# A change to a kernel

A Trainium2 kernel in Tile. Each change is traced through the code before it is run; then its result is given, and at the end why.

## The inputs

From the reference program:

~~~python
D_MODEL = 1024
BATCH = 1
SEQ = 1024
DEPTH = 1
DEC_BATCH = 1
DEC_SEQ = 2048
PAST_LEN = 128
D_MIX = D_MODEL
D_SSM = D_MIX // 2
D_ATTN = D_MIX - D_SSM
SSM_GROUP = 16
N_SSM_GROUPS = D_SSM // SSM_GROUP
SSM_STATE = 64
HEAD_DIM = 64
N_HEADS = D_ATTN // HEAD_DIM
N_KV_HEADS = 2
GQA_GROUP = N_HEADS // N_KV_HEADS
WINDOW = 128
BLOCK = 128
N_BUCKETS = 32
MAX_DISTANCE = 128
RMS_EPS = 1e-6
NEG_INF = -1e30
STEP_MIN = 0.001
STEP_MAX = 0.1
D_IN_PROJ = 2 * D_SSM + D_ATTN + 2 * N_KV_HEADS * HEAD_DIM + D_ATTN
SPLITS = (D_SSM, 2 * D_SSM, 2 * D_SSM + D_ATTN,
          2 * D_SSM + D_ATTN + N_KV_HEADS * HEAD_DIM,
          2 * D_SSM + D_ATTN + 2 * N_KV_HEADS * HEAD_DIM)
kernel_name = "hymba_s5_window_gqa_encoder"
_first_inputs = setup_inputs
_narrow_inputs = setup_inputs
~~~

The reference program's inputs, by name, type and shape:

~~~text
x_prompt: float32 [1, 1024, 1024]
x_sample: float32 [1, 2048, 1024]
norm_w: float32 [1, 1024]
w_in: float32 [1, 1024, 2304]
lam_re: float32 [1, 2, 32, 64]
lam_im: float32 [1, 2, 32, 64]
log_step: float32 [1, 2, 32]
b_re: float32 [1, 2, 32, 64, 16]
b_im: float32 [1, 2, 32, 64, 16]
c_re: float32 [1, 2, 32, 16, 64]
c_im: float32 [1, 2, 32, 16, 64]
d_skip: float32 [1, 32, 16]
w_glu: float32 [1, 512, 512]
b_glu: float32 [1, 512]
ssm_norm_w: float32 [1, 512]
sink: float32 [1, 8]
attn_norm_w: float32 [1, 512]
w_out: float32 [1, 1024, 1024]
rel_bias: float32 [32, 8]
final_norm_w: float32 [1024]
~~~

## The kernel

This version passes the check below. Parts that the changes do not touch are left out, as marked.

~~~python
import math
from contextlib import ExitStack
import numpy as np
import concourse.bass as bass
import concourse.tile as tile
from concourse import mybir
from concourse._compat import with_exitstack
F32 = mybir.dt.float32
F32R = mybir.dt.float32r
BF16 = mybir.dt.bfloat16
I32 = mybir.dt.int32
AF = mybir.ActivationFunctionType
ALU = mybir.AluOpType
PSUM = bass.MemoryType.PSUM
DRAM = bass.MemoryType.DRAM
P = 128
SEQS = (1024, 2048)
NTOK = sum(SEQS)
DM = 1024
KM = DM // P
HALF = 512
NH = 8
HD = 64
NG = 32
NDG = 64
GH = 16
T = 8
UNIT = 1024
NU = NTOK // UNIT
UC = UNIT // T
CH = 256
NBLK = NTOK // P
EPS = 1e-6
NEG = -1e30
COL_U, COL_Z, COL_Q, COL_V = 0, 512, 1024, 1664
QK = 640
VZ = 640
def f32(t):
    return t.bitcast(F32)
# ... lines 40 to 42 left out
def hymba_layer_kernel(ctx, tc, x, xt, w_in, nw, lre, lim, lstep, bre, bim, cre, cim, dsk, w_glu, bglu,
                       snw, anw, sink, w_out, relb, fnw, ident_d, flip_d, onehot, out):
    nc = tc.nc
    V, A, G, TE = nc.vector, nc.scalar, nc.gpsimd, nc.tensor
    def pool(name, bufs=1, side=None, space=None):
        kw = {"reuse_waits": "tile"}
        if space is DRAM:
            kw = {}
        if space is not None:
            kw["space"] = space
        if side is not None:
            kw["side"] = side
        return tc.tile_pool(name=name, bufs=bufs, **kw)
    def load(dst, src):
        nc.sync.dma_start(out=dst, in_=src)
    def store(dst, src):
# ... lines 59 to 71 stand in the diff
    csc = dp.tile([P, NDG, P], F32, name="csc")
    msc = dp.tile([P, NG, P], F32, name="msc")
    bvsc = dp.tile([NH, 512], F32, name="bvsc")
    ident = cp.tile([P, P], F32, name="ident")
    load(ident, ident_d)
    nw_sb = cp.tile([P, KM], F32, name="nw_sb")
    load(nw_sb, nw)
    nwq_sb = cp.tile([P, KM], F32, name="nwq_sb")
    V.tensor_scalar_mul(nwq_sb, nw_sb, 0.125)
    ones = cp.tile([P, 1], F32, name="ones")
    V.memset(ones, 1.0)
    ssq = cp.tile([P, NBLK], F32, name="ssq")
    rstd = cp.tile([P, NBLK], F32, name="rstd")
    ssq_s = cp.tile([P, NBLK], F32, name="ssq_s")
    rs_s = cp.tile([P, NBLK], F32, name="rs_s")
    sq_s = cp.tile([P, NBLK], F32, name="sq_s")
# ... lines 88 to 92 left out
    nsgn = cp.tile([P, 1], F32, name="nsgn")
    V.memset(nsgn[0:64], 1.0)
    V.memset(nsgn[64:128], -1.0)
    rsp = ctx.enter_context(pool("rsp", bufs=2))
    def rsqrt(eng, dst, src, n, scale, sq=None):
        v = rsp.tile([P, n], F32, tag=f"rv{n}", name="rv")
        eng.tensor_scalar(out=v, in0=src, scalar1=scale, scalar2=EPS, op0=ALU.mult, op1=ALU.add)
        yi = rsp.tile([P, n], I32, tag=f"ry{n}", name="ry")
        eng.tensor_scalar(out=yi, in0=v.bitcast(I32), scalar1=-0.5, scalar2=1597463007.0,
# ... lines 102 to 127 stand in the diff
        TE.matmul(ps, lhsT=wh, rhs=xl, start=False, stop=False)
        TE.matmul(ps, lhsT=wl, rhs=xh, start=False, stop=last)
    def ssm_prep(prep, prep2, pps):
        cnt = [0]
        def sm(n=NDG, dt=F32, p=prep2):
            cnt[0] += 1
            return p.tile([P, n], dt, tag=f"s{cnt[0]}", name=f"s{cnt[0]}")
        def tt(o, a, b, op):
            V.tensor_tensor(out=o, in0=a, in1=b, op=op)
        def ts(o, a, s1, op0, s2=None, op1=None):
            if op1 is None:
# ... lines 139 to 142 left out
        for h in range(2):
            load(lr[64 * h:64 * h + 64], lre)
            load(li[64 * h:64 * h + 64], lim)
        load(dt, lstep.partition_broadcast(P) if len(lstep.shape) == 1 else
             bass.AP(tensor=lstep.tensor, offset=lstep.offset, ap=[[0, P], [1, NDG]]))
        MAGIC = 12582912.0
        def exp_(o, xin):
            xc, n, r, p, h, e1, e2 = sm(), sm(), sm(), sm(), sm(), sm(dt=I32), sm(dt=I32)
            ts(xc, xin, -174.0, ALU.max, 174.0, ALU.min)
            ts(n, xc, 1.4426950408889634, ALU.mult, MAGIC, ALU.add)
# ... lines 153 to 168 left out
        mag, th = sm(), sm()
# ... lines 170 to 178 left out
        for cc in (c1, c2, c3):
# ... lines 180 to 182 left out
        A.activation(out=sn, in_=th, func=AF.Sin)
# ... lines 184 to 186 left out
        A.activation(out=cs, in_=kk, func=AF.Sin)
# ... lines 188 to 193 left out
        nr, den, q1, q2, cr, ci, cis = sm(), sm(), sm(), sm(), sm(), sm(), sm()
# ... lines 195 to 198 left out
        V.reciprocal(out=den, in_=den)
# ... lines 200 to 219 left out
        V.tensor_copy(out=a_r, in_=pr[:, T])
# ... lines 221 to 226 left out
        G.tensor_copy(out=pbr[:, :, bw], in_=pr[:, :, bw])
# ... lines 228 to 256 left out
        NB = 8
        for dg0 in range(0, NDG, NB):
            slot = 1 if dg0 < NG else 0
            st = prep2.tile([P, NB, T, GH], F32, tag="bst", name="bst", bufs=2)
            s2 = prep2.tile([P, NB, T, GH], F32, tag="bst2", name="bst2", bufs=1)
            eng = V if dg0 % (4 * NB) else G
# ... lines 263 to 266 left out
                ps = pps.tile([P, 4, P], F32, tag="pp", name="pstr")
# ... lines 268 to 273 left out
    def ssm_prep_c(prep, prep3, pps, xb, pcr, pci):
# ... lines 275 to 283 left out
        V.tensor_tensor(out=dd, in0=ident[0:GH, 0:GH].unsqueeze(1).to_broadcast([GH, NG, GH]),
                        in1=ds_sb.unsqueeze(2).to_broadcast([GH, NG, GH]), op=ALU.mult)
        NB = 4
        W = T * GH
        for g0 in range(0, NG, NB):
            sts = []
            for d in range(2):
                st = prep3.tile([P, NB, T + 1, GH], F32, tag=f"cst{d}", name=f"cst{d}", bufs=2)
                s2 = prep3.tile([P, NB, T + 1, GH], F32, tag=f"cs2{d}", name=f"cs2{d}", bufs=1)
                eng = V if (g0 // NB) % 2 == 0 or d == 0 else G
                dg0 = d * NG + g0
                bp = lambda t: view(t, dg0, [[1, NB], [NDG, T + 1], [0, GH]])
                bx = lambda t: view(t, dg0 * GH, [[GH, NB], [0, T + 1], [1, GH]])
                eng.tensor_tensor(out=st, in0=bx(c1), in1=bp(pcr), op=ALU.mult)
                eng.tensor_tensor(out=s2, in0=bx(c2), in1=bp(pci), op=ALU.mult)
                eng.tensor_tensor(out=st, in0=st, in1=s2, op=ALU.add)
                o = 1 if d == 0 else 0
                store(csc[:, dg0:dg0 + NB], st[:, :, o:o + T].rearrange("p g t h -> p g (t h)"))
                sts.append(st)
            e = prep3.tile([GH, NB, 15 * GH], F32, tag="e", name="e", bufs=2)
            ps = [pps.tile([P, 4, P], F32, tag="pp", name=f"psk{d}") for d in range(2)]
            for i in range(NB):
                for d in range(2):
                    o = 0 if d == 0 else 1
                    TE.matmul(ps[d][0:GH, i], lhsT=xb[:, d * NG + g0 + i],
                              rhs=sts[d][:, i, o:o + T].rearrange("p t h -> p (t h)"), start=True, stop=True)
            V.tensor_tensor(out=e[:, :, W - GH:W], in0=ps[0][0:GH, :, 0:GH], in1=dd[:, g0:g0 + NB], op=ALU.add)
            V.tensor_tensor(out=e[:, :, W - GH:W], in0=ps[1][0:GH, :, W - GH:W], in1=e[:, :, W - GH:W], op=ALU.add)
            A.copy(out=e[:, :, W:], in_=ps[0][0:GH, :, GH:])
            A.copy(out=e[:, :, 0:W - GH], in_=ps[1][0:GH, :, 0:W - GH])
            for j in range(T):
                store(msc[GH * j:GH * j + GH, g0:g0 + NB], e[:, :, (T - 1 - j) * GH:(T - 1 - j) * GH + W])
# ... lines 316 to 324 stand in the diff
        V.memset(S[:, NG:NDG, nk:nk + 1], 0.0)
        NB = 4
        per = 512 // nk
        n = 0
        for g0 in range(0, NG, NB):
            u = load_u(up, units, g0, NB)
            for d in range(2):
                dg0 = d * NG + g0
# ... lines 333 to 339 stand in the diff
                    if n % 2:
                        V.tensor_copy(out=dst, in_=ps)
                    else:
                        A.copy(out=dst, in_=ps)
                    n += 1
    def scan(tp, S, nk):
        row = nk + 1
        def col(k, p0, p1):
            f = 1 + k
            b = NG * row + nk - 1 - k
            s = S[p0:p1]
            return view(s, f, [[b - f, 2], [row, NG]])
        v2 = lambda t: t.rearrange("p (d g) -> p d g", d=2)
        for k in range(1, nk):
            t1 = tp.tile([P, NDG], F32, tag="t1", name="t1", bufs=2)
            t2 = tp.tile([P, NDG], F32, tag="t2", name="t2", bufs=2)
            V.tensor_tensor(out=v2(t2[0:64]), in0=col(k - 1, 64, 128), in1=v2(a_i[64:128]), op=ALU.mult)
            V.tensor_tensor(out=v2(t2[64:128]), in0=col(k - 1, 0, 64), in1=v2(a_i[0:64]), op=ALU.mult)
            V.tensor_tensor(out=v2(t1), in0=col(k - 1, 0, P), in1=v2(a_r), op=ALU.mult)
            V.tensor_tensor(out=v2(t1), in0=v2(t1), in1=col(k, 0, P), op=ALU.add)
            V.tensor_tensor(out=col(k, 0, P), in0=v2(t1), in1=v2(t2), op=ALU.add)
    def c_map(up, pps, S, units, nk):
        NB = 4
        per = 512 // nk
        for g0 in range(0, NG, NB):
            u = load_u(up, units, g0, NB)
            m = up.tile([P, NB, P], F32, tag="m", name="m", bufs=2)
            load(m, msc[:, g0:g0 + NB])
            c = up.tile([P, 2, NB, P], F32, tag="c", name="c", bufs=2)
# ... lines 369 to 387 stand in the diff
    pps = p1.enter_context(pool("ps1", space=PSUM))
    wh = wp.tile([P, KM, 1024], F32R, name="w1h")
    wl = wp.tile([P, KM, 1024], F32R, name="w1l")
    usts = {}
    def rms_chunk(c):
        for b in (2 * c, 2 * c + 1):
            xr = wp.tile([P, DM], F32, tag="xtok", name="xtok", bufs=2)
            load(xr, x[b * P:(b + 1) * P])
            jk = wp.tile([P, DM], BF16, tag="jk", name="jk", bufs=1)
            A.activation(out=jk, in_=xr, func=AF.Square, accum_out=ssq[:, b:b + 1])
        rsqrt(G, rstd[:, 2 * c:2 * c + 2], ssq[:, 2 * c:2 * c + 2], 2, 1.0 / DM)
        ps = pps.tile([P, CH], F32, tag="pr", name="psr", bufs=1)
        for i in range(2):
            TE.matmul(ps[:, i * P:(i + 1) * P], lhsT=rstd[:, 2 * c + i:2 * c + i + 1].to_broadcast([P, P]),
                      rhs=ident, start=True, stop=True)
        rr = wp.tile([P, CH], F32, tag="rr", name="rr", bufs=2)
# ... lines 404 to 444 stand in the diff
    with pool("bm1", side=right) as up:
# ... lines 446 to 480 stand in the diff
        for ft in range(5):
            ps = pps.tile([P, CH], F32, tag="pj", name="psq", bufs=3)
            f = slice(ft * P, (ft + 1) * P)
            for k in range(KM):
                mm3(ps, qh[:, k, f], ql[:, k, f], hi[:, k], lo[:, k], k == 0, k == KM - 1)
# ... lines 486 to 493 stand in the diff
        for i in range(2):
            b = 2 * c + i
            tk = slice(i * P, (i + 1) * P)
            pv = [pps.tile([P, 320], F32, tag="pv", name="psv", bufs=4) for _ in range(2)]
            for k in range(KM):
                for xx, ww, st, sp_ in ((hi, vh, k == 0, False), (hi, vl, False, False), (lo, vh, False, k == KM - 1)):
                    for n in range(2):
                        TE.matmul(pv[n], lhsT=xx[:, k, tk], rhs=ww[:, k, n * 320:(n + 1) * 320], start=st, stop=sp_)
            vt = wp.tile([P, P], F32, tag="vt", name="vt", bufs=2)
            zt = wp.tile([P, HALF], F32, tag="zat", name="zat", bufs=2)
            rb = rstd[:, b:b + 1]
# ... lines 505 to 511 stand in the diff
    woh = p4c.tile([P, KM, DM], F32R, name="woh")
    wol = p4c.tile([P, KM, DM], F32R, name="wol")
    bias = p4c.tile([P, NH, 384], F32, name="bias")
    fn_sb = p4c.tile([P, DM], F32, name="fn_sb")
    sk = p4c.tile([P, NH], F32, name="sk")
    nsk = p4c.tile([P, NH], F32, name="nsk")
    def p4_consts(tp, pps):
        wsc = tp.tile([P, 8], F32, name="wsc")
        load(wsc[:, 0:4], snw)
        load(wsc[:, 4:8], anw)
        V.tensor_scalar_mul(wsc[:, 0:4], wsc[:, 0:4], 0.5)
        for k in range(KM):
            split_w(woh[:, k], wol[:, k], tp, w_out[k * P:(k + 1) * P], DM, wsc[:, k:k + 1])
        load(fn_sb, bass.AP(tensor=fnw.tensor, offset=fnw.offset, ap=[[0, P], [1, DM]]))
        load(sk, bass.AP(tensor=sink.tensor, offset=sink.offset, ap=[[0, P], [1, NH]]))
        V.tensor_scalar_mul(nsk, sk, -1.0)
        rb = tp.tile([33, NH], F32, name="rb")
        V.memset(rb, NEG)
        load(rb[0:32], relb)
        oh = tp.tile([33, 512], F32, name="oh")
# ... lines 532 to 538 stand in the diff
        store(bvsc, bv)
# ... lines 540 to 546 stand in the diff
        c_map(up, pps, S_s, [1, 2], 2 * UC)
    es_s.close()
    with pool("ps4", space=PSUM, bufs=2) as pps, pool("glu") as gp:
        wgh = gp.tile([P, 4, HALF], F32R, name="wgh")
        wgl = gp.tile([P, 4, HALF], F32R, name="wgl")
        for k in range(4):
            split_w(wgh[:, k], wgl[:, k], gp, w_glu[k * P:(k + 1) * P], HALF, 1.0)
        hb = gp.tile([P, 4], F32, name="hb")
        load(hb, bglu)
        V.tensor_scalar_mul(hb, hb, 0.5)
        with pool("p4ct") as tp:
            p4_consts(tp, pps)
        for un in range(NU):
# ... lines 560 to 566 stand in the diff
                glo = gp.tile([P, 4, 512], F32R, tag="glo", name="glo", bufs=2)
                cs = slice(64 * hf, 64 * hf + 64)
                gv = [gr[ft][:, :, cs].rearrange("p j c -> p c j") for ft in range(4)]
                nat = lambda t: t.rearrange("p (c j) -> p c j", j=T)
                for ft in range(4):
                    A.copy(out=nat(ghi[:, ft]), in_=gv[ft])
                    eng = G if ft % 2 else V
                    eng.tensor_tensor(out=nat(glo[:, ft]), in0=gv[ft], in1=nat(f32(ghi[:, ft])), op=ALU.subtract)
                sqs = []
                for ot in range(4):
                    ps = pps.tile([P, 512], F32, tag="pg", name="psg", bufs=3)
                    f = slice(ot * P, (ot + 1) * P)
                    for k in range(4):
                        mm3(ps, wgh[:, k, f], wgl[:, k, f], ghi[:, k], glo[:, k], k == 0, k == 3)
                    t = gp.tile([P, 512], F32, tag="gt", name="gt_", bufs=2)
                    A.activation(out=t, in_=ps, func=AF.Tanh, bias=hb[:, ot:ot + 1], scale=0.5)
                    V.scalar_tensor_tensor(out=nat(t), in0=nat(t), scalar=1.0, in1=gv[ot], op0=ALU.add, op1=ALU.mult)
                    sq = gp.tile([P, 512], F32, tag="gsq", name="gsq", bufs=5)
                    A.activation(out=sq, in_=t, func=AF.Square)
                    sqs.append(sq)
                    zt = gp.tile([P, 512], F32, tag="gz", name="gz", bufs=2)
                    load(zt, zssc[un][f, hf * 512:(hf + 1) * 512])
                    eng = V if ot % 2 else G
                    eng.tensor_tensor(out=zt, in0=t, in1=zt, op=ALU.mult)
                    store(yssc[un][f, hf * 512:(hf + 1) * 512], zt)
                pq = pps.tile([P, 4], F32, tag="pq", name="psq_", bufs=1)
                for i in range(4):
                    for ot in range(4):
                        TE.matmul(pq[:, i:i + 1], lhsT=sqs[ot][:, i * P:(i + 1) * P], rhs=ones,
                                  start=ot == 0, stop=ot == 3)
                b0 = un * 8 + hf * 4
                V.tensor_copy(out=ssq_s[:, b0:b0 + 4], in_=pq)
# ... lines 599 to 605 stand in the diff
        n = s // P
        for b in range(n):
# ... lines 608 to 613 stand in the diff
        m = (w1 - w0) * P
        tk = slice((s0 + w0) * P, (s0 + w1) * P)
        kt = p4.tile([P, 2, 2, (SB + 2) * P], F32R, tag="kt", name="kt", bufs=2)
# ... lines 617 to 736 stand in the diff
    large = 8 + sum((n >= t).astype(np.int64) for t in (12, 16, 23, 32, 46, 64, 91))
    bucket = np.where(rel > 0, 16, 0) + np.where(n < 8, n, large)
    bucket = np.where(n <= P, bucket, 32)
    return (bucket[None, :] == np.arange(33)[:, None]).astype(np.float32)
def layout(inp):
    a = {k: np.asarray(v) for k, v in inp.items()}
    x = np.concatenate([a["x_prompt"][0], a["x_sample"][0]], axis=0)
    dgp = lambda t: t[0].transpose(2, 0, 1).reshape(64, NDG)
# ... lines 745 to 755 stand in the diff
    import concourse.bacc as _bacc
    from concourse.bass_utils import run_bass_kernel_spmd as _run
    nc = _bacc.Bacc("TRN2", target_bir_lowering=False, num_devices=1)
    arrays, args = {}, []
    for i, a in enumerate(layout(inputs)):
        a = np.ascontiguousarray(a)
        arrays[f"in_{i}_dram"] = a
        args.append(nc.dram_tensor(f"in_{i}_dram", a.shape, mybir.dt.from_np(a.dtype), kind="ExternalInput").ap())
    args.append(nc.dram_tensor("out_0_dram", (NTOK, DM), F32, kind="ExternalOutput").ap())
# ... lines 765 to 769 left out
~~~

## The check

Each version is built for the chip and then run in the instruction-level simulator with its race detector on. The run must end, and the outputs must be finite and agree with the reference within bounds. A version can fail by a data race, a semaphore race, a deadlock, NaN or inf, wrong values, a read of memory that it has not written, or a refusal by the build. The simulator fills memory that was never written with NaN and refuses most reads of bytes that still belong to an earlier tile. Tile gives a tile its slot at its first write; tiles of one tag take their slots in the order in which the code first writes them, while other ready work may be reordered; a deadlock over slots is found when the kernel is built.

## Change 1, to the kernel above

~~~diff
--- before.py
+++ after.py
@@ -59,13 +59,13 @@
         nc.sync.dma_start(out=dst, in_=src)
     cp = ctx.enter_context(pool("const"))
     dp = ctx.enter_context(pool("scratch", space=DRAM))
-    usc = [dp.tile([T, NG, GH, UC], F32, name=f"usc{u}") for u in range(NU)]
-    gsc = [dp.tile([T, NG, GH, UC], F32, name=f"gsc{u}") for u in range(NU)]
+    usc = [dp.tile([T, GH, NG, UC], F32, name=f"usc{u}") for u in range(NU)]
+    gsc = [dp.tile([T, GH, NG, UC], F32, name=f"gsc{u}") for u in range(NU)]
     zssc = [dp.tile([HALF, UNIT], F32, name=f"zssc{u}") for u in range(NU)]
     yssc = [dp.tile([HALF, UNIT], F32, name=f"yssc{u}") for u in range(NU)]
     qkh = dp.tile([QK, NTOK], F32, name="qkh")
     qkl = dp.tile([QK, NTOK], F32, name="qkl")
-    vsc = dp.tile([NTOK, P], F32, name="vsc")
+    vsc = dp.tile([NTOK, 2 * P], F32, name="vsc")
     zasc = dp.tile([NTOK, HALF], F32, name="zasc")
     rrsc = dp.tile([P, NTOK], F32, name="rrsc")
     bsc = dp.tile([P, NDG, P], F32, name="bsc")
@@ -102,26 +102,35 @@
                           op0=ALU.mult, op1=ALU.add)
         y = yi.bitcast(F32)
         b = rsp.tile([P, n], F32, tag=f"rb{n}", name="rb")
-        for it in range(4):
-            eng.tensor_tensor(out=b, in0=y, in1=y, op=ALU.mult)
-            eng.tensor_tensor(out=b, in0=b, in1=v, op=ALU.mult)
+        for it in range(3):
+            if n == 1:
+                eng.tensor_scalar(out=b, in0=y, scalar1=y, scalar2=v, op0=ALU.mult, op1=ALU.mult)
+            else:
+                eng.tensor_tensor(out=b, in0=y, in1=y, op=ALU.mult)
+                eng.tensor_tensor(out=b, in0=b, in1=v, op=ALU.mult)
             eng.tensor_scalar(out=b, in0=b, scalar1=-0.5, scalar2=1.5, op0=ALU.mult, op1=ALU.add)
-            d = dst if it == 3 else y
+            d = dst if it == 2 else y
             eng.tensor_tensor(out=d, in0=y, in1=b, op=ALU.mult)
         if sq is not None:
             eng.tensor_tensor(out=sq, in0=dst, in1=v, op=ALU.mult)
-    def split_w(hi, lo, wr, src, n, scale):
-        raw = wr.tile([P, n], F32, tag="wraw", name="wraw")
+    def split_w(hi, lo, wr, src, n, scale, bufs=3):
+        raw = wr.tile([P, n], F32, tag="wraw", name="wraw", bufs=bufs)
         load(raw, src)
         A.activation(out=hi, in_=raw, func=AF.Copy, scale=scale)
         V.scalar_tensor_tensor(out=lo, in0=raw, scalar=scale, in1=f32(hi), op0=ALU.mult, op1=ALU.subtract)
-    def load_x(xp, c, raw_bufs):
-        raw = xp.tile([P, KM, CH], F32, tag="xraw", name="xraw", bufs=raw_bufs)
-        load(raw, xt[:, c * CH:(c + 1) * CH].rearrange("(k p) t -> p k t", p=P))
+    def load_x(xp, c, parts=1, mid=None):
+        raw = xp.tile([P, KM, CH], F32, tag="xraw", name="xraw", bufs=1)
         hi = xp.tile([P, KM, CH], F32R, tag="xhi", name="xhi", bufs=2)
         lo = xp.tile([P, KM, CH], F32R, tag="xlo", name="xlo", bufs=2)
-        A.activation(out=hi, in_=raw, func=AF.Copy)
-        G.tensor_tensor(out=lo, in0=raw, in1=f32(hi), op=ALU.subtract)
+        n = KM // parts
+        for i in range(parts):
+            s = slice(i * n, (i + 1) * n)
+            if mid is not None:
+                mid(i)
+            load(raw[:, s], xt[:, c * CH:(c + 1) * CH].rearrange("(k p) t -> p k t", p=P)[:, s])
+            A.activation(out=hi[:, s], in_=raw[:, s], func=AF.Copy)
+            eng = V if parts > 1 and i % 2 == 0 else G
+            eng.tensor_tensor(out=lo[:, s], in0=raw[:, s], in1=f32(hi[:, s]), op=ALU.subtract)
         return hi, lo
     def mm3(ps, wh, wl, xh, xl, first, last):
         TE.matmul(ps, lhsT=wh, rhs=xh, start=first, stop=False)
@@ -316,9 +325,7 @@
     def load_u(up, units, g0, ng):
         u = up.tile([P, ng, len(units) * UC], F32, tag="ug", name="ug", bufs=2)
         for n, un in enumerate(units):
-            for j in range(T):
-                load(u[GH * j:GH * j + GH, :, n * UC:(n + 1) * UC],
-                     usc[un][j, g0:g0 + ng].rearrange("g h c -> h g c"))
+            load(u[:, :, n * UC:(n + 1) * UC], usc[un][:, :, g0:g0 + ng].rearrange("j h g c -> (j h) g c"))
         return u
     def b_map(up, pps, S, units, nk):
         V.memset(S[:, 0:NG, 0:1], 0.0)
@@ -333,7 +340,7 @@
                 bm = up.tile([P, NB, P], F32, tag="bm", name="bm", bufs=3)
                 load(bm, bsc[:, dg0:dg0 + NB])
                 for i0 in range(0, NB, per):
-                    ps = pps.tile([P, per, nk], F32, tag="pm", name="psb")
+                    ps = pps.tile([P, per, nk], F32, tag="pm", name="psb", bufs=2)
                     for i in range(per):
                         TE.matmul(ps[:, i], lhsT=bm[:, i0 + i], rhs=u[:, i0 + i], start=True, stop=True)
                     dst = S[:, dg0 + i0:dg0 + i0 + per, 1 - d:1 - d + nk]
@@ -369,19 +376,18 @@
             for d in range(2):
                 load(c[:, d], csc[:, d * NG + g0:d * NG + g0 + NB])
             for i0 in range(0, NB, per):
-                ps = pps.tile([P, per, nk], F32, tag="pm", name="psc")
+                ps = pps.tile([P, per, nk], F32, tag="pm", name="psc", bufs=2)
                 for i in range(per):
                     gi = i0 + i
                     TE.matmul(ps[:, i], lhsT=m[:, gi], rhs=u[:, gi], start=True, stop=False)
                     TE.matmul(ps[:, i], lhsT=c[:, 0, gi], rhs=S[:, g0 + gi, 0:nk], start=False, stop=False)
                     TE.matmul(ps[:, i], lhsT=c[:, 1, gi], rhs=S[:, NG + g0 + gi, 1:1 + nk],
                               start=False, stop=True)
-                yt = up.tile([P, per, nk], F32, tag="yt", name="yt", bufs=3)
+                yt = up.tile([P, per, nk], F32, tag="yt", name="yt", bufs=2)
                 A.activation(out=yt, in_=ps, func=AF.Gelu_apprx_tanh)
                 for n, un in enumerate(units):
-                    for j in range(T):
-                        store(gsc[un][j, g0 + i0:g0 + i0 + per].rearrange("g h c -> h g c"),
-                              yt[GH * j:GH * j + GH, :, n * UC:(n + 1) * UC])
+                    store(gsc[un][:, :, g0 + i0:g0 + i0 + per].rearrange("j h g c -> (j h) g c"),
+                          yt[:, :, n * UC:(n + 1) * UC])
     right = "right"
     p1 = ExitStack()
     wp = p1.enter_context(pool("w1"))
@@ -404,41 +410,60 @@
         A.copy(out=rr, in_=ps)
         store(rrsc[:, c * CH:(c + 1) * CH], rr)
         return rr
+    def w1_half(h, k):
+        s = slice(h * 512, (h + 1) * 512)
+        split_w(wh[:, k, s], wl[:, k, s], wp, w_in[k * P:(k + 1) * P, COL_U + h * 512:COL_U + (h + 1) * 512],
+                512, nw_sb[:, k:k + 1], bufs=4)
     def p1_chunk(c):
         un, cc = divmod(c, UNIT // CH)
-        hi, lo = load_x(wp, c, 1)
+        if c == 0:
+            hi, lo = load_x(wp, c, parts=4, mid=lambda i: (w1_half(0, 2 * i), w1_half(0, 2 * i + 1)))
+        else:
+            hi, lo = load_x(wp, c)
         rr = rms_chunk(c)
+        if c == 0:
+            for k in range(KM):
+                w1_half(1, k)
         nc_ = CH // T
+        pss = {}
+        def proj(ft, k):
+            if k == 0:
+                pss[ft] = pps.tile([P, CH], F32, tag="pj", name="psj", bufs=4)
+            f = slice(ft * P, (ft + 1) * P)
+            mm3(pss[ft], wh[:, k, f], wl[:, k, f], hi[:, k], lo[:, k], k == 0, k == KM - 1)
+        if c == 0:
+            for k in range(KM):
+                for ft in range(4):
+                    proj(ft, k)
         for ft in range(8):
-            ps = pps.tile([P, CH], F32, tag="pj", name="psj", bufs=3)
-            for k in range(KM):
-                f = slice(ft * P, (ft + 1) * P)
-                mm3(ps, wh[:, k, f], wl[:, k, f], hi[:, k], lo[:, k], k == 0, k == KM - 1)
-            if ft < 4:
-                if cc == 0:
-                    usts[ft] = wp.tile([P, T, UC], F32, tag="ust", name=f"ust{ft}", bufs=4)
-                perm = lambda t: t.rearrange("p (c j) -> p c j", j=T)
-                V.tensor_tensor(out=usts[ft][:, :, cc * nc_:(cc + 1) * nc_].rearrange("p j c -> p c j"),
-                                in0=perm(ps), in1=perm(rr), op=ALU.mult)
-                if cc == UNIT // CH - 1:
-                    store(usc[un][:, 8 * ft:8 * ft + 8].rearrange("j g h c -> (g h) j c"), usts[ft])
-            else:
-                zt = wp.tile([P, CH], F32, tag="zt", name="zt", bufs=2)
-                V.tensor_tensor(out=zt, in0=ps, in1=rr, op=ALU.mult)
-                A.activation(out=zt, in_=zt, func=AF.Silu)
-                store(zssc[un][(ft - 4) * P:(ft - 3) * P, cc * CH:(cc + 1) * CH], zt)
-    for h in range(2):
-        for k in range(KM):
-            s = slice(h * 512, (h + 1) * 512)
-            split_w(wh[:, k, s], wl[:, k, s], wp, w_in[k * P:(k + 1) * P, COL_U + h * 512:COL_U + (h + 1) * 512],
-                    512, nw_sb[:, k:k + 1])
+            if c or ft >= 4:
+                for k in range(KM):
+                    proj(ft, k)
+            ps = pss[ft]
+            with tc.high_priority():
+                p1_evac(ft, c, un, cc, nc_, ps, rr)
+    def p1_evac(ft, c, un, cc, nc_, ps, rr):
+        if ft < 4:
+            if cc == 0:
+                usts[ft] = wp.tile([P, T, UC], F32, tag="ust", name=f"ust{ft}", bufs=4)
+            perm = lambda t: t.rearrange("p (c j) -> p c j", j=T)
+            V.tensor_tensor(out=usts[ft][:, :, cc * nc_:(cc + 1) * nc_].rearrange("p j c -> p c j"),
+                            in0=perm(ps), in1=perm(rr), op=ALU.mult)
+            if cc == UNIT // CH - 1:
+                store(usc[un][:, 4 * ft:4 * ft + 4].rearrange("j h g c -> (h g) j c"), usts[ft])
+        else:
+            zt = wp.tile([P, CH], F32, tag="zt", name="zt", bufs=2)
+            V.tensor_tensor(out=zt, in0=ps, in1=rr, op=ALU.mult)
+            A.activation(out=zt, in_=zt, func=AF.Silu)
+            store(zssc[un][(ft - 4) * P:(ft - 3) * P, cc * CH:(cc + 1) * CH], zt)
+    SPLIT = 4
+    for c in range(SPLIT):
+        p1_chunk(c)
     with pool("prep", side=right) as prep:
         with pool("prep2", side=right) as prep2:
             r = ssm_prep(prep, prep2, pps)
         with pool("prep3", side=right) as prep3:
             ssm_prep_c(prep, prep3, pps, *r)
-        for c in range(4):
-            p1_chunk(c)
     sp_es = ExitStack()
     spp = sp_es.enter_context(pool("sprompt", side=right))
     S_p = spp.tile([P, NDG, UC + 1], F32, name="S_p")
@@ -446,35 +471,38 @@
         b_map(up, pps, S_p, [0], UC)
     scp = sp_es.enter_context(pool("scan1", side=right))
     scan(scp, S_p, UC)
-    for c in range(4, 12):
+    for c in range(SPLIT, 12):
         p1_chunk(c)
     p1.close()
     es_s = ExitStack()
     ssp = es_s.enter_context(pool("ssample"))
     S_s = ssp.tile([P, NDG, 2 * UC + 1], F32, name="S_s")
-    with pool("ps15", space=PSUM, bufs=4) as pps, pool("m15") as up:
-        c_map(up, pps, S_p, [0], UC)
+    p2 = ExitStack()
+    ww = p2.enter_context(pool("w2w"))
+    qh = ww.tile([P, KM, QK], F32R, name="w2qh")
+    ql = ww.tile([P, KM, QK], F32R, name="w2ql")
+    vh = ww.tile([P, KM, VZ], F32R, name="w2vh")
+    vl = ww.tile([P, KM, VZ], F32R, name="w2vl")
+    with pool("ps15", space=PSUM, bufs=4) as pps:
+        with pool("m15") as up:
+            b_map(up, pps, S_s, [1, 2], 2 * UC)
+        for k in range(KM):
+            r_ = w_in[k * P:(k + 1) * P]
+            split_w(qh[:, k, 0:512], ql[:, k, 0:512], ww, r_[:, COL_Q:COL_Q + 512], 512, nwq_sb[:, k:k + 1], bufs=2)
+            split_w(qh[:, k, 512:640], ql[:, k, 512:640], ww, r_[:, COL_Q + 512:COL_Q + 640], 128, nw_sb[:, k:k + 1], bufs=2)
+        scan(ww, S_s, 2 * UC)
+        for k in range(KM):
+            r_ = w_in[k * P:(k + 1) * P]
+            for s0 in (0, 320):
+                split_w(vh[:, k, s0:s0 + 320], vl[:, k, s0:s0 + 320], ww, r_[:, COL_V + s0:COL_V + s0 + 320], 320,
+                        nw_sb[:, k:k + 1], bufs=2)
+        with pool("m16") as up:
+            c_map(up, pps, S_p, [0], UC)
         sp_es.close()
-        b_map(up, pps, S_s, [1, 2], 2 * UC)
-    p2 = ExitStack()
     wp = p2.enter_context(pool("w2"))
     pps = p2.enter_context(pool("ps2", space=PSUM))
-    scan(wp, S_s, 2 * UC)
-    qh = wp.tile([P, KM, QK], F32R, name="w2qh")
-    ql = wp.tile([P, KM, QK], F32R, name="w2ql")
-    vh = wp.tile([P, KM, VZ], F32R, name="w2vh")
-    vl = wp.tile([P, KM, VZ], F32R, name="w2vl")
-    for k in range(KM):
-        r_ = w_in[k * P:(k + 1) * P]
-        split_w(qh[:, k, 0:512], ql[:, k, 0:512], wp, r_[:, COL_Q:COL_Q + 512], 512, nwq_sb[:, k:k + 1])
-        split_w(qh[:, k, 512:640], ql[:, k, 512:640], wp, r_[:, COL_Q + 512:COL_Q + 640], 128, nw_sb[:, k:k + 1])
-    for k in range(KM):
-        r_ = w_in[k * P:(k + 1) * P]
-        for s0 in (0, 320):
-            split_w(vh[:, k, s0:s0 + 320], vl[:, k, s0:s0 + 320], wp, r_[:, COL_V + s0:COL_V + s0 + 320], 320,
-                    nw_sb[:, k:k + 1])
     for c in range(12):
-        hi, lo = load_x(wp, c, 1)
+        hi, lo = load_x(wp, c)
         rr = wp.tile([P, CH], F32, tag="rr", name="rr2", bufs=2)
         load(rr, rrsc[:, c * CH:(c + 1) * CH])
         tok = slice(c * CH, (c + 1) * CH)
@@ -486,8 +514,9 @@
             t = wp.tile([P, CH], F32, tag="qt", name="qt", bufs=2)
             th = wp.tile([P, CH], F32R, tag="qth", name="qth", bufs=2)
             tl = wp.tile([P, CH], F32R, tag="qtl", name="qtl", bufs=2)
-            V.tensor_tensor(out=t, in0=ps, in1=rr, op=ALU.mult)
-            A.copy(out=th, in_=t)
+            with tc.high_priority():
+                V.tensor_tensor(out=t, in0=ps, in1=rr, op=ALU.mult)
+                A.copy(out=th, in_=t)
             G.tensor_tensor(out=tl, in0=t, in1=f32(th), op=ALU.subtract)
             store(qkh[f, tok], f32(th))
             store(qkl[f, tok], f32(tl))
@@ -505,7 +534,11 @@
             A.activation(out=vt, in_=pv[0][:, 0:128], func=AF.Copy, scale=rb)
             A.activation(out=zt[:, 0:192], in_=pv[0][:, 128:320], func=AF.Silu, scale=rb)
             A.activation(out=zt[:, 192:512], in_=pv[1], func=AF.Silu, scale=rb)
-            store(vsc[b * P:(b + 1) * P], vt)
+            vt2 = wp.tile([P, 2, 2, HD], F32R, tag="vt2", name="vt2", bufs=2)
+            v3 = vt.rearrange("p (k d) -> p k d", k=2)
+            A.copy(out=vt2[:, :, 0], in_=v3)
+            G.tensor_tensor(out=vt2[:, :, 1], in0=v3, in1=f32(vt2[:, :, 0]), op=ALU.subtract)
+            store(vsc[b * P:(b + 1) * P], f32(vt2).rearrange("p k l d -> p (k l d)"))
             store(zasc[b * P:(b + 1) * P], zt)
     p2.close()
     p4c = ctx.enter_context(pool("p4c", side=right))
@@ -532,7 +565,7 @@
         load(oh, onehot)
         fl = tp.tile([P, P], F32, name="fl")
         load(fl, flip_d)
-        ps = pps.tile([P, 512], F32, tag="pm", name="psbv")
+        ps = pps.tile([P, 512], F32, tag="pm", name="psbv", bufs=2)
         TE.matmul(ps[0:NH], lhsT=rb, rhs=oh, start=True, stop=True)
         bv = tp.tile([NH, 512], F32, name="bv")
         V.tensor_copy(out=bv, in_=ps[0:NH])
@@ -540,7 +573,7 @@
         bf = tp.tile([P, NH, 384], F32, name="bf")
         load(bf, bass.AP(tensor=bvsc.tensor, offset=bvsc.offset, ap=[[1, P], [512, NH], [1, 384]]))
         for h in range(NH):
-            ps = pps.tile([P, 512], F32, tag="pm", name="psbf")
+            ps = pps.tile([P, 512], F32, tag="pm", name="psbf", bufs=2)
             TE.matmul(ps[:, 0:384], lhsT=fl, rhs=bf[:, h], start=True, stop=True)
             V.tensor_copy(out=bias[:, h], in_=ps[:, 0:384])
     with pool("ps3", space=PSUM, bufs=2) as pps, pool("m3") as up:
@@ -560,7 +593,7 @@
             gr = []
             for ft in range(4):
                 gt = gp.tile([P, T, UC], F32, tag="gr", name="gr", bufs=5)
-                load(gt, gsc[un][:, 8 * ft:8 * ft + 8].rearrange("j g h c -> (g h) j c"))
+                load(gt, gsc[un][:, 4 * ft:4 * ft + 4].rearrange("j h g c -> (h g) j c"))
                 gr.append(gt)
             for hf in range(2):
                 ghi = gp.tile([P, 4, 512], F32R, tag="ghi", name="ghi", bufs=2)
@@ -599,7 +632,7 @@
         rsqrt(V, rs_s, ssq_s, NBLK, 0.25 / HALF, sq=sq_s)
     p4 = ctx.enter_context(pool("p4"))
     pps = ctx.enter_context(pool("ps5", space=PSUM))
-    SB = 4
+    SB = 2
     blocks = []
     t0 = 0
     for s in SEQS:
@@ -608,6 +641,7 @@
             blocks.append((t0 // P + b, t0 // P, n, b))
         t0 += s
     kw = {}
+    st = {}
     def load_kv(sb, s0, n, b):
         w0 = max(b - 1, 0)
         w1 = min(b + SB + 1, n)
@@ -617,120 +651,211 @@
         for d in range(2):
             for hl, sc in ((0, qkh), (1, qkl)):
                 load(f32(kt[64 * d:64 * d + 64, :, hl, 0:m]), sc[512:640, tk].rearrange("(k d) t -> d k t", k=2))
-        vt = p4.tile([P, SB + 2, P], F32, tag="vt4", name="vt4", bufs=2)
-        load(vt[:, 0:w1 - w0], vsc[tk].rearrange("(b p) f -> p b f", p=P))
+        vt = p4.tile([P, SB + 2, 2 * P], F32R, tag="vt4", name="vt4", bufs=2)
+        load(f32(vt[:, 0:w1 - w0]), vsc[tk].rearrange("(b p) f -> p b f", p=P))
         kw[sb] = (kt, vt, w0)
-    st = {}
-    def stage_a(i):
+    def a_load(i):
         bg, s0, n, b = blocks[i]
         if b % SB == 0:
             load_kv(bg // SB, s0, n, b)
-        if i % 2 == 0:
-            qt = p4.tile([P, NH, 2 * P], F32R, tag="qt4", name="qt4", bufs=2)
-            tk = slice(bg * P, (bg + 2) * P)
-            for hl, sc in ((0, qkh), (1, qkl)):
-                load(f32(qt[64 * hl:64 * hl + 64]), sc[0:512, tk].rearrange("(h d) t -> d h t", d=HD))
-            st["q"] = qt
-        qt = st["q"]
+        qt = p4.tile([P, NH, P], F32R, tag="qt4", name="qt4", bufs=2)
+        tk = slice(bg * P, (bg + 1) * P)
+        for hl, sc in ((0, qkh), (1, qkl)):
+            load(f32(qt[64 * hl:64 * hl + 64]), sc[0:512, tk].rearrange("(h d) t -> d h t", d=HD))
         kt, vt, w0 = kw[bg // SB]
         k0 = max(b - 1, 0)
         k1 = min(b + 2, n)
-        nk = (k1 - k0) * P
-        bo = (k0 - b + 1) * P
-        ko = (k0 - w0) * P
-        q_ = slice((i % 2) * P, (i % 2) * P + P)
-        mx = p4.tile([P, NH], F32, tag="mx", name="mx", bufs=2)
-        sc = []
-        for h in range(NH):
-            kv = h // 4
-            ps = pps.tile([P, 384], F32, tag="sc", name="pssc", bufs=2)
-            TE.matmul(ps[:, 0:nk], lhsT=qt[:, h, q_], rhs=kt[:, kv, 0, ko:ko + nk], start=True, stop=False)
-            TE.matmul(ps[:, 0:nk], lhsT=qt[:, h, q_], rhs=kt[:, kv, 1, ko:ko + nk], start=False, stop=True)
-            s_ = p4.tile([P, 384], F32, tag="s", name="s", bufs=10)
-            V.tensor_tensor_reduce(out=s_[:, 0:nk], in0=ps[:, 0:nk], in1=bias[:, h, bo:bo + nk],
-                                   op0=ALU.add, op1=ALU.max, scale=1.0, scalar=NEG, accum_out=mx[:, h:h + 1])
-            sc.append(s_)
-        nm = p4.tile([P, NH], F32, tag="nm", name="nm", bufs=2)
-        V.scalar_tensor_tensor(out=nm, in0=mx, scalar=-1.0, in1=nsk, op0=ALU.mult, op1=ALU.min)
-        se = p4.tile([P, NH], F32, tag="se", name="se", bufs=2)
-        V.tensor_tensor(out=se, in0=sk, in1=nm, op=ALU.add)
-        den = p4.tile([P, NH], F32, tag="den", name="den", bufs=2)
-        A.activation(out=se, in_=se, func=AF.Exp)
-        for h in range(NH):
-            A.activation(out=sc[h][:, 0:nk], in_=sc[h][:, 0:nk], func=AF.Exp, bias=nm[:, h:h + 1],
-                         accum_out=den[:, h:h + 1])
-        V.tensor_tensor(out=den, in0=den, in1=se, op=ALU.add)
-        V.reciprocal(out=den, in_=den)
-        st[i] = (sc, den, vt, (k0 - w0), (k1 - k0))
-    def stage_b(i):
-        bg = blocks[i][0]
-        sc, den, vt, kb0, nkb = st.pop(i)
-        za = p4.tile([P, HALF], F32, tag="za", name="za", bufs=2)
-        load(za, zasc[bg * P:(bg + 1) * P])
-        po = pps.tile([P, NH, HD], F32, tag="po", name="po", bufs=1)
-        for h in range(NH):
-            pt = pps.tile([P, 3, P], F32, tag="pt", name="pt", bufs=2)
-            for j in range(nkb):
-                TE.transpose(pt[:, j], sc[h][:, j * P:(j + 1) * P], ident)
-            pT = p4.tile([P, 3, P], F32, tag="pT", name="pT", bufs=4)
-            if h % 8 in (1, 4, 6):
-                V.tensor_copy(out=pT[:, 0:nkb], in_=pt[:, 0:nkb])
-            else:
-                A.copy(out=pT[:, 0:nkb], in_=pt[:, 0:nkb])
-            kv = h // 4
-            for j in range(nkb):
-                TE.matmul(po[:, h], lhsT=pT[:, j], rhs=vt[:, kb0 + j, kv * HD:(kv + 1) * HD],
-                          start=j == 0, stop=j == nkb - 1)
+        st[i] = dict(qt=qt, kt=kt, vt=vt, ko=(k0 - w0) * P, bo=(k0 - b + 1) * P, nk=(k1 - k0) * P,
+                     kb0=k0 - w0, nkb=k1 - k0, sc=[None] * NH, bg=bg)
+        for nm in ("mx", "nm", "se", "den"):
+            st[i][nm] = p4.tile([P, NH], F32, tag=nm, name=nm, bufs=3)
+    def a_qk(i, h):
+        d = st[i]
+        nk, ko, bo = d["nk"], d["ko"], d["bo"]
+        ps = pps.tile([P, 384], F32, tag="sc", name="pssc", bufs=2)
+        for hl in range(2):
+            TE.matmul(ps[:, 0:nk], lhsT=d["qt"][:, h], rhs=d["kt"][:, h // 4, hl, ko:ko + nk],
+                      start=hl == 0, stop=hl == 1)
+        s_ = p4.tile([P, 384], F32, tag="s", name="s", bufs=12)
+        V.tensor_tensor_reduce(out=s_[:, 0:nk], in0=ps[:, 0:nk], in1=bias[:, h, bo:bo + nk],
+                               op0=ALU.add, op1=ALU.max, scale=1.0, scalar=NEG, accum_out=d["mx"][:, h:h + 1])
+        d["sc"][h] = s_
+    def a_nm(i, kv):
+        d = st[i]
+        hs = slice(4 * kv, 4 * kv + 4)
+        V.scalar_tensor_tensor(out=d["nm"][:, hs], in0=d["mx"][:, hs], scalar=-1.0, in1=nsk[:, hs],
+                               op0=ALU.mult, op1=ALU.min)
+        V.tensor_tensor(out=d["se"][:, hs], in0=sk[:, hs], in1=d["nm"][:, hs], op=ALU.add)
+    def a_exp(i, h):
+        d = st[i]
+        s_ = d["sc"][h][:, 0:d["nk"]]
+        A.activation(out=s_, in_=s_, func=AF.Exp, bias=d["nm"][:, h:h + 1], accum_out=d["den"][:, h:h + 1])
+        if h % 4 == 3:
+            hs = slice(h - 3, h + 1)
+            A.activation(out=d["se"][:, hs], in_=d["se"][:, hs], func=AF.Exp)
+    def a_den(i, kv):
+        d = st[i]
+        hs = slice(4 * kv, 4 * kv + 4)
+        V.tensor_tensor(out=d["den"][:, hs], in0=d["den"][:, hs], in1=d["se"][:, hs], op=ALU.add)
+        V.reciprocal(out=d["den"][:, hs], in_=d["den"][:, hs])
+    def b_tr(i, h):
+        d = st[i]
+        n = d["nkb"]
+        if h % 4 == 0:
+            for nm in ("ph", "pl"):
+                t = p4.tile([P, 12 * P], F32R, tag=nm, name=nm, bufs=2)
+                d[nm] = t[:, 0:4 * n * P].rearrange("p (h j q) -> p h j q", h=4, j=n)
+        pt = pps.tile([P, 3, P], F32, tag="pt", name="pt", bufs=2)
+        for j in range(n):
+            TE.transpose(pt[:, j], d["sc"][h][:, j * P:(j + 1) * P], ident)
+        ph, pl = d["ph"][:, h % 4], d["pl"][:, h % 4]
+        A.copy(out=ph, in_=pt[:, 0:n])
+        V.tensor_tensor(out=pl, in0=pt[:, 0:n], in1=f32(ph), op=ALU.subtract)
+    def b_pv(i, kv):
+        d = st[i]
+        n = d["nkb"]
+        pv = pps.tile([P, 4, P], F32, tag="pv", name="pv", bufs=1)
+        for j in range(n):
+            for pp in (d["ph"], d["pl"]):
+                TE.matmul(pv, lhsT=d["vt"][:, d["kb0"] + j, kv * P:(kv + 1) * P], rhs=pp[:, :, j],
+                          start=j == 0 and pp is d["ph"], stop=j == n - 1 and pp is d["pl"])
+        vl_ = p4.tile([HD, 4, P], F32, tag="vlo", name="vlo", bufs=2)
+        A.copy(out=vl_, in_=pv[64:128])
+        V.tensor_tensor(out=vl_, in0=pv[0:64], in1=vl_, op=ALU.add)
+        d["ot"] = vl_
+    def b_out(i, kv):
+        d = st[i]
+        if kv == 0:
+            d["tm"] = pps.tile([P, 512], F32, tag="tm", name="tm", bufs=1)
+        for h in range(4):
+            hh = 4 * kv + h
+            TE.transpose(d["tm"][:, hh * HD:(hh + 1) * HD], d["ot"][:, h], ident[0:64, 0:64])
+    def b_fin(i):
+        d = st[i]
+        bg = d["bg"]
         at = p4.tile([P, HALF], F32, tag="at", name="at", bufs=2)
-        V.tensor_tensor(out=at.rearrange("p (h d) -> p h d", h=NH), in0=po,
-                        in1=den.unsqueeze(2).to_broadcast([P, NH, HD]), op=ALU.mult)
+        V.tensor_tensor(out=at.rearrange("p (h d) -> p h d", h=NH),
+                        in0=d["tm"].rearrange("p (h d) -> p h d", h=NH),
+                        in1=d["den"].unsqueeze(2).to_broadcast([P, NH, HD]), op=ALU.mult)
         jk = p4.tile([P, DM], BF16, tag="jk4", name="jk4", bufs=1)
         ra = p4.tile([P, 1], F32, tag="ra", name="ra", bufs=2)
         A.activation(out=jk[:, 0:HALF], in_=at, func=AF.Square, accum_out=ra)
         rsqrt(G, ra, ra, 1, 1.0 / HALF)
         G.tensor_tensor(out=ra, in0=ra, in1=sq_s[:, bg:bg + 1], op=ALU.mult)
-        V.scalar_tensor_tensor(out=at, in0=at, scalar=ra[:, 0:1], in1=za, op0=ALU.mult, op1=ALU.mult)
-        st["b", i] = at
-    def stage_c(i):
-        bg = blocks[i][0]
-        un, bu = divmod(bg, 8)
-        at = st.pop(("b", i))
+        d["at"], d["ra"] = at, ra
+    def b_gate(i):
+        d = st[i]
+        V.scalar_tensor_tensor(out=d["at"], in0=d["at"], scalar=d["ra"][:, 0:1], in1=d["za"],
+                               op0=ALU.mult, op1=ALU.mult)
+    def c_load(i):
+        d = st[i]
+        un, bu = divmod(d["bg"], 8)
         yt = p4.tile([P, 4, P], F32, tag="ys4", name="ys4", bufs=2)
         load(yt, yssc[un][:, bu * P:(bu + 1) * P].rearrange("(k p) t -> p k t", p=P))
-        xr = p4.tile([P, DM], F32, tag="x4", name="x4", bufs=2)
-        load(xr, x[bg * P:(bg + 1) * P])
+        za = p4.tile([P, HALF], F32, tag="za", name="za", bufs=2)
+        load(za, zasc[d["bg"] * P:(d["bg"] + 1) * P])
+        d.update(za=za, yt=yt)
+    def c_load_x(i):
+        d = st[i]
+        d["x"] = p4.tile([P, DM], F32, tag="x4", name="x4", bufs=3)
+        load(d["x"], x[d["bg"] * P:(d["bg"] + 1) * P])
+    def c_ssm(i):
+        d = st[i]
+        yt = d["yt"]
         mh = p4.tile([P, 8, P], F32R, tag="mh", name="mh", bufs=2)
         ml = p4.tile([P, 8, P], F32R, tag="ml", name="ml", bufs=2)
         A.copy(out=mh[:, 0:4], in_=yt)
         G.tensor_tensor(out=ml[:, 0:4], in0=yt, in1=f32(mh[:, 0:4]), op=ALU.subtract)
-        pm = pps.tile([P, 4, P], F32, tag="pm5", name="pm5", bufs=1)
+        d.update(mh=mh, ml=ml)
+    def c_mix(i):
+        d = st[i]
+        mh, ml = d["mh"], d["ml"]
+        pm = pps.tile([P, 4, P], F32, tag="pv", name="pm5", bufs=1)
         for k in range(4):
-            TE.transpose(pm[:, k], at[:, k * P:(k + 1) * P], ident)
+            TE.transpose(pm[:, k], d["at"][:, k * P:(k + 1) * P], ident)
         A.copy(out=mh[:, 4:8], in_=pm)
         V.tensor_tensor(out=ml[:, 4:8], in0=pm, in1=f32(mh[:, 4:8]), op=ALU.subtract)
-        o = p4.tile([P, DM], F32, tag="o", name="o", bufs=2)
-        pn = [pps.tile([P, 512], F32, tag="pn", name="pn", bufs=2) for _ in range(2)]
-        for k in range(8):
-            for xx, ww, s_, e_ in ((mh, woh, k == 0, False), (mh, wol, False, False), (ml, woh, False, k == 7)):
-                for n in range(2):
-                    TE.matmul(pn[n], lhsT=xx[:, k], rhs=ww[:, k, n * 512:(n + 1) * 512], start=s_, stop=e_)
-        for n in range(2):
-            f = slice(n * 512, (n + 1) * 512)
-            V.scalar_tensor_tensor(out=o[:, f], in0=pn[n], scalar=rs_s[:, bg:bg + 1], in1=xr[:, f],
-                                   op0=ALU.mult, op1=ALU.add)
+    def c_mm(i, n, k):
+        d = st[i]
+        if k == 0:
+            d["pn", n] = pps.tile([P, 512], F32, tag="pn", name="pn", bufs=2)
+        f = slice(n * 512, (n + 1) * 512)
+        mm3(d["pn", n], d["mh"][:, k], d["ml"][:, k], woh[:, k, f], wol[:, k, f], k == 0, k == KM - 1)
+    def c_res(i, n):
+        d = st[i]
+        f = slice(n * 512, (n + 1) * 512)
+        V.scalar_tensor_tensor(out=d["x"][:, f], in0=d["pn", n], scalar=rs_s[:, d["bg"]:d["bg"] + 1],
+                               in1=d["x"][:, f], op0=ALU.mult, op1=ALU.add)
+    def c_fin1(i):
+        d = st[i]
         jk = p4.tile([P, DM], BF16, tag="jk4", name="jk4", bufs=1)
         rf = p4.tile([P, 1], F32, tag="rf", name="rf", bufs=2)
-        A.activation(out=jk, in_=o, func=AF.Square, accum_out=rf)
+        A.activation(out=jk, in_=d["x"], func=AF.Square, accum_out=rf)
         rsqrt(G, rf, rf, 1, 1.0 / DM)
-        V.scalar_tensor_tensor(out=o, in0=o, scalar=rf[:, 0:1], in1=fn_sb, op0=ALU.mult, op1=ALU.mult)
+        d["rf"] = rf
+    def c_fin2(i):
+        d = st.pop(i)
+        o, bg = d["x"], d["bg"]
+        V.scalar_tensor_tensor(out=o, in0=o, scalar=d["rf"][:, 0:1], in1=fn_sb, op0=ALU.mult, op1=ALU.mult)
         store(out[bg * P:(bg + 1) * P], o)
-    for i in range(NBLK + 2):
-        if i < NBLK:
-            stage_a(i)
-        if 1 <= i <= NBLK:
-            stage_b(i - 1)
-        if i >= 2:
-            stage_c(i - 2)
+    def ok(i):
+        return 0 <= i < NBLK
+    def attn_slot(p, h):
+        ia, ib, it, ic, io = p, p - 1, p - 2, p - 3, p - 4
+        if ok(ia):
+            a_qk(ia, h)
+        if ok(it) and h == 0:
+            b_pv(it, 1)
+        if ok(ib):
+            b_tr(ib, h)
+        if h >= 4 and ok(ia):
+            a_exp(ia, h - 4)
+        if h < 4 and ok(ib):
+            a_exp(ib, h + 4)
+        if ok(ic):
+            for j in range(2):
+                c_mm(ic, h // 4, (h % 4) * 2 + j)
+        if h == 0 and ok(io):
+            c_res(io, 1)
+        if h == 4 and ok(ic):
+            c_res(ic, 0)
+        if h == 0 and ok(ib):
+            a_den(ib, 0)
+        if h == 4 and ok(ib):
+            a_den(ib, 1)
+            b_pv(ib, 0)
+        if h == 1:
+            if ok(it):
+                b_out(it, 1)
+            if ok(io):
+                c_fin1(io)
+        if h == 2 and ok(it):
+            b_fin(it)
+            c_ssm(it)
+        if h == 3 and ok(ia):
+            a_nm(ia, 0)
+        if h == 4 and ok(ia + 1):
+            a_load(ia + 1)
+        if h == 5:
+            if ok(ib):
+                b_out(ib, 0)
+            if ok(it):
+                b_gate(it)
+                c_load_x(it)
+            if ok(io):
+                c_fin2(io)
+        if h == 6:
+            if ok(it):
+                c_mix(it)
+            if ok(ib):
+                c_load(ib)
+        if h == 7 and ok(ia):
+            a_nm(ia, 1)
+    with tc.manual_schedule():
+        a_load(0)
+        for p in range(NBLK + 5):
+            for h in range(NH):
+                attn_slot(p, h)
 def t5_onehot():
     rel = np.arange(512) - 255
     n = np.abs(rel)
@@ -745,11 +870,14 @@
     cols = lambda t: t.reshape(-1, P).T
     b4 = lambda t: t[0].transpose(2, 0, 1, 3).reshape(64, NDG, GH)
     c4 = lambda t: t[0].transpose(3, 0, 1, 2).reshape(64, NDG, GH)
+    ssm = np.arange(HALF).reshape(NG, GH).T.ravel()
+    w_in = a["w_in"][0][:, np.concatenate([ssm, HALF + ssm, np.arange(2 * HALF, COL_V + VZ)])]
+    w_out = a["w_out"][0][np.concatenate([ssm, np.arange(HALF, DM)])]
     return [
-        x, x.T, a["w_in"][0], cols(a["norm_w"]), dgp(a["lam_re"]), dgp(a["lam_im"]),
+        x, x.T, w_in, cols(a["norm_w"]), dgp(a["lam_re"]), dgp(a["lam_im"]),
         a["log_step"].reshape(1, NDG), b4(a["b_re"]), b4(a["b_im"]), c4(a["c_re"]), c4(a["c_im"]),
-        a["d_skip"][0].T, a["w_glu"][0], cols(a["b_glu"]), cols(a["ssm_norm_w"]), cols(a["attn_norm_w"]),
-        a["sink"].reshape(1, NH), a["w_out"][0], a["rel_bias"], a["final_norm_w"].reshape(1, DM),
+        a["d_skip"][0].T, a["w_glu"][0][ssm][:, ssm], cols(a["b_glu"][0][ssm]), cols(a["ssm_norm_w"][0][ssm]), cols(a["attn_norm_w"]),
+        a["sink"].reshape(1, NH), w_out, a["rel_bias"], a["final_norm_w"].reshape(1, DM),
         np.eye(P, dtype=np.float32), np.ascontiguousarray(np.eye(P, dtype=np.float32)[::-1]), t5_onehot(),
     ]
 def kernel(**inputs):
~~~

### Trace

1. The hunks, in order:
 - DRAM scratch: `usc`/`gsc` become `[T, GH, NG, UC]`, and `vsc` doubles to 256 columns.
 - `rsqrt`: three iterations, with a two-scalar form for n = 1.
 - `split_w`: a `bufs` argument. `load_x`: parts and `mid`.
 - `load_u`, `c_map`: one DMA over 128 partitions; `pm` bufs 2, `yt` bufs 2.
 - Phase 1: `w1_half`, k-outer projection for chunk 0, `pj` bufs 4, `p1_evac`, chunks moved ahead of the prep pools.
 - Phase 2: weights in a new pool `w2w`, `b_map`/`scan`/`c_map` reordered, `vt2` hi/lo split.
 - Attention: rewritten into per-head slots under `tc.manual_schedule()`, SB = 2, new tags `ph`, `pl`, `vlo`, `tm`.
 - `layout`: SSM channels permuted.

2. Does the permutation agree with the new scratch shapes? `arange(512).reshape(32,16).T.ravel()` sets new channel h*32+g to old g*16+h. Feature tile ft then holds h = 4ft..4ft+3 for all 32 g, which is `usc[un][:, 4 * ft:4 * ft + 4]` as `(h g) j c`. `load_u` merges `(j h)`, giving partition 16j+h as before. `w_in` u and z columns, both axes of `w_glu`, `b_glu`, `ssm_norm_w` and the first 512 rows of `w_out` all carry the same order. Consistent.

3. Is `rsqrt` still accurate? The seed error near 1.8e-3 becomes about 5e-6 after one step and about 4e-11 after two, below fp32 rounding, so three steps suffice. For n = 1 both pointer scalars are fp32 `[P, 1]`. No fault.

4. PSUM banks. `ps1`: `pj` 4 + `pr` 1 + `pp` 1 + `pm` 2 = 8. `ps4`: `pg` 3 + `pq` 1 + `pm` 2 = 6. `ps5`: `sc` 2 + `pt` 2 + `pv` 1 + `tm` 1 + `pn` 2 = 8. All fit. Chunk 0 opens four accumulation groups at once, but each holds its own `pj` slot, hence its own bank; the Trainium skill's PSUM page confines a `first_mm` clear to one bank. Closed.

5. SBUF in bytes per partition.
 - Phase 2 loop: `S_s` 65792, `w2w` 81920 + 4096 + 1024, `w2` 56320, together 209152. The SBUF page gives about 208 KiB usable, leaving about 3,700 for constants.
 - The printed constants with `rsp` come to about 2.1 KB, and two `[P, 64]` tiles `a_r`/`a_i` add 512. Lines 88 to 92 are left out; the printed part fits.
 - `m16`: 152832 + 33024 + 1024 + 20480 = 207360, smaller.
 - Attention: `p4c` 81984 + `p4` 123392 = 205376. It fits.

6. V split: `vt2` is `[P, k, l, d]`, stored as 256 columns. `b_pv` takes `kv * P:(kv + 1) * P`, that is hi in output rows 0..63 and lo in rows 64..127. `vl_` copies rows 64..127 to SBUF, and the add has one PSUM input. Legal.

7. Slots under the manual order, block i running at p = i.
 - `s`, 12 slots: `b_tr` of the previous block frees one per head, so at most about 9 are live.
 - `x4`: loaded at i+2 h=5, last used at i+4 h=5, so 3 live. It fits.
 - `pn`: n = 0 is evacuated at h=4 and n = 1 at the next p's h=0, after the next n = 0 group has taken the free slot. No cycle.
 - `tm`: `b_out(.,0)` at h=5, `b_out(.,1)` at the next h=1, read at h=2, free before the next h=5.
 - `vt4`: blocks 2s and 2s+1 are last read at 2s+3 h=0; the load of sb+2 comes at 2s+3 h=4.
 
 No deadlock in these.

8. Softmax order. `a_nm(ia, 0)` at h=3 follows the four scores; exps of heads 0..3 run at h=4..7 and of heads 4..7 at the next p's h=0..3. `b_tr(ib, 4)` at h=4 follows its exp at h=0. `a_den(ib, 1)` at h=4 follows the exp of head 7 at h=3. In order.

9. Which tile does `b_pv` read? `b_tr` runs `if h % 4 == 0:` and rebinds `d["ph"]` and `d["pl"]` to new tiles, at h=0 and again at h=4. `b_pv` looks up `d["ph"]`, `d["pl"]` when called. The calls for block 0 at p = 1:
 - h=0: `b_tr(0, 0)` binds tile A and writes `ph[:, 0]`.
 - h=1, 2, 3: heads 1, 2, 3 fill A's indices 1..3.
 - h=4: the slot body first reaches `if ok(ib): b_tr(ib, h)`, so `b_tr(0, 4)` binds tile B and writes B index 0 only. Further down, `if h == 4 and ok(ib):` calls `b_pv(ib, 0)`.
 
 Does any reference to A survive to that call? `b_pv` uses only `for pp in (d["ph"], d["pl"])`, so it gets B.

10. What does B hold then? `rhs=pp[:, :, j]` covers all four head indices. Index 0 holds head 4's probabilities; indices 1..3 are written by `b_tr(0, 5..7)` at h=5..7, later in program order. For block 0, nkb = 2, so each index spans 256 columns and 768 of the 1024 columns read in B are not yet written through this tile. With bufs=2, B is the tag's second slot, never used by `ph` or `pl` before. Its bytes are untouched or left by an earlier pool's tiles.

11. Could the scheduler run the later `b_tr` writes first? They follow `b_pv` in program order, so they are write-after-read on B and must wait for it. They cannot serve the read.

12. Does the kv = 1 call share this? `b_pv(it, 1)` at h=0 stands before `b_tr(ib, 0)` and belongs to another block's dict, so it reads B complete. Only kv = 0 is affected, in every block. Had the stale bytes been readable, heads 0..3 would still be wrong, because A is never read.

13. Forecast. The first-half `b_pv` at p = 1, h = 4 reads three quarters of a fresh `ph` tile before any write of it. This is certain on every schedule, and earlier phases show no fault in the printed lines. The simulator should stop at that matmul's unwritten operand, ahead of any comparison of values; NaN or wrong values would be the later symptoms.

Verdict before the run: it reads memory that it has not written, or goes out of bounds (chance of passing: 3 in 100).

### Result

The version read memory that it had not written, or went out of bounds.

~~~text
RuntimeError: Attempt to read data for sbuf tensor ph_12072 (id: 1721) accessed memory that's potentially conflicting with
  - glo_11687 (line 600, id: 1664)
  - ghi_11802 (line 599, id: 1677)
~~~

## Trying a fix

Steps 9 and 10 found this. `ph_12072` (id 1721) is their tile B. Its unwritten part still belongs to `glo_11687` (line 600, id 1664) and `ghi_11802` (line 599, id 1677), tiles of the closed `glu` pool. `b_pv(ib, 0)` must precede `b_tr(ib, 4)`.

~~~diff
--- before.py
+++ after.py
@@ -807,4 +807,6 @@
         if ok(it) and h == 0:
             b_pv(it, 1)
+        if ok(ib) and h == 4:
+            b_pv(ib, 0)
         if ok(ib):
             b_tr(ib, h)
@@ -824,5 +826,4 @@
         if h == 4 and ok(ib):
             a_den(ib, 1)
-            b_pv(ib, 0)
         if h == 1:
             if ok(it):
~~~

At h = 4 `d["ph"]` and `d["pl"]` still name tile A, filled by heads 0 to 3, when `b_pv(ib, 0)` looks them up. Tile counts do not change: the single `pv` slot was drained at h = 0 and is taken again by `c_mix` at h = 6, and A is read before its slot is reused. The remaining risk is a fault in later slots that this stop hid, in values or in manual ordering. Chance of passing: 85 in 100.

The patched version passed the check.

The run confirms that the patch cures the fault; the patched version was not run on a chip. It only moves `b_pv(ib, 0)`, and gives up that call's late place in slot h = 4: on TensorE it now precedes the head 4 transposes and two `c_mm` calls. "must precede" is too strong: a reference to tile A kept past the rebinding would serve as well. `d["ot"]` is also rebound, but each is read first.

## Why change 1 failed

The deciding rule is that of the code itself: a name in a dictionary gives the tile bound last, and the order of calls inside the slot settles which one that is. The refusal comes from the task's check, which refuses most reads of bytes that still belong to an earlier tile. Before the change, `stage_b` read each head's `pT` through a local name, right after writing it.

A chip would be harmed: by the code, heads 0 to 3 would be formed from head 4's probabilities and stale bytes, and no product would read the first pair. That is not run.

The trace in hindsight. The forecast was right, and steps 9 and 10 decided it.

Step 3 is false in its numbers: "The seed error near 1.8e-3 becomes about 5e-6 after one step and about 4e-11 after two". The constant 1597463007 gives a seed error near 3.4e-2, so the errors are about 1.8e-3 after one step, 5e-6 after two and 3e-11 after three. Three steps still suffice.

Step 12's "A is never read" holds for the products only: `b_tr` itself reads the first `ph` tile in `in1=f32(ph)` to form `pl`.

Step 5 left the constants partly open over left-out lines 88 to 92; the patched version, with the same tiles, settles that space. It likewise settles the slot orders of step 7, at the build.

To carry over. When a stage is cut into interleaved slots that share a per-block dictionary, check for each key that is rebound mid-block whether every reader of the old tile looks the key up before the rebinding, or holds its own reference to that tile, following the call order inside the slot.
